# A change to a kernel

A Trainium2 kernel in raw Bass. Each change is traced through the code before it is run; then its result is given, and at the end why.

## The inputs

From the reference program:

~~~python
D_MODEL = 1024
BATCH = 1
SEQ = 512
DEPTH = 1
N_GROUPS = 4
GROUP_WIDTH = D_MODEL // N_GROUPS
HEAD_DIM = 64
GROUP_HEADS = GROUP_WIDTH // HEAD_DIM
CONV_CH = GROUP_WIDTH
CONV_WIDTH = 3
NSA_HEADS = GROUP_HEADS
CMP_LEN = 32
CMP_STRIDE = 16
SLC_LEN = 64
N_SLC = 16
WINDOW = 512
CMP_HIDDEN = GROUP_WIDTH
MLA_HEADS = GROUP_HEADS
Q_LORA = 3 * GROUP_WIDTH // 4
KV_LORA = GROUP_WIDTH // 2
NOPE_DIM = HEAD_DIM
ROPE_DIM = HEAD_DIM // 2
V_DIM = HEAD_DIM
ROPE_THETA = 10000.0
SB_HEADS = GROUP_HEADS
N_BUCKETS = 32
MAX_DISTANCE = 128
D_FF = 4 * D_MODEL
Q_BLOCK = 128
EPS = 1e-6
A_SIZES = [CONV_CH] * 3
NSA_SIZES = [NSA_HEADS * HEAD_DIM] + [HEAD_DIM] * 6 + [3 * NSA_HEADS]
MLA_SIZES = [Q_LORA, KV_LORA, ROPE_DIM]
SB_SIZES = [SB_HEADS * HEAD_DIM] * 3
IN_SIZES = A_SIZES + NSA_SIZES + MLA_SIZES + SB_SIZES
IN_COLS = sum(IN_SIZES)
f32 = jnp.float32
MEM_LEN = 256
HG_HEADS = 4
HG_KEY_DIM = 128
HG_VAL_DIM = 128
HG_KW = HG_HEADS * HG_KEY_DIM
HG_CHUNK = 64
def setup_inputs(seed=0):
    out = dict(first_inputs(seed))
    for name, value in second_inputs(seed + 1).items():
        if name != "x":
            out[name + "_2"] = value
    return out
def setup_inputs(seed=0):
    import zlib
    import numpy as np
    out = dict(_drawn_inputs(seed))
    spreads = {}
    factors = {'conv_b': 6.658,
     'nsa_q_norm': 8.0,
     'nsa_k_norm': 8.0,
     'mla_q_a_norm': 7.111,
     'mla_kv_norm': 5.164,
     'mla_q_norm': 7.855,
     'mla_k_norm': 7.165,
     'out_norm_w': 3.592,
     'norm2_w': 3.543,
     'norm_mix_2': 8.0,
     'lower_bounds_2': 8.0,
     'hg_norm_2': 8.0,
     'attn_sink_2': 8.0,
     'norm_mem_2': 8.0,
     'norm_mem_kv_2': 8.0,
     'norm_ffn_2': 20.468,
     'conv_b_2': 56.433,
     'final_norm_2': 8.039}
    for name, (base, spread) in spreads.items():
        noise = np.random.default_rng([zlib.crc32(name.encode()), seed]).standard_normal(out[name].shape)
        drawn = base * np.exp(spread * noise) if base else spread * noise
        out[name] = __import__('jax').numpy.asarray(drawn.astype(out[name].dtype))
    for name, factor in factors.items():
        out[name] = (out[name] * factor).astype(out[name].dtype)
    return out
~~~

## The kernel

This version passes the check below. Parts that the changes do not touch are left out, as marked.

~~~python
import math
from contextlib import ExitStack
import numpy as np
import concourse.bass as bass
from concourse import mybir
ALU = mybir.AluOpType
ACT = mybir.ActivationFunctionType
AX_X = mybir.AxisListType.X
F32 = mybir.dt.float32
F32R = mybir.dt.float32r
I32 = mybir.dt.int32
U32 = mybir.dt.uint32
P = 128
S = 512
D = 1024
TT = S // P
KT = D // P
EPS = 1e-6
MASKED = -1e30
NO_KEY = 1e28
SLOTS = 3
SLOT = 2048
PAIRS = 2
PART = 1024
# ... lines 25 to 32 left out
def make_consts():
# ... lines 34 to 38 left out
    row, col = np.arange(P)[:, None], np.arange(P)[None, :]
# ... lines 40 to 75 left out
    at, where = 0, {}
# ... lines 77 to 93 left out
def two_blocks(nc, A, out):
    consts, where, _ = make_consts()
    ctx = ExitStack()
    with ctx:
        def sb(name, cols, dt=F32):
            return ctx.enter_context(nc.sbuf_tensor(name, [P, cols], dt))
        def sem(name):
            return ctx.enter_context(nc.semaphore(name))
# ... lines 102 to 120 left out
        col_at, at = {}, 0
# ... lines 122 to 124 left out
        def col(name, i=0, rows=slice(0, P)):
            return col_sb[rows, col_at[name] + i:col_at[name] + i + 1]
        ring = sb("ring", SLOTS * SLOT)
        res = sb("res", KT * S)
        w_high = sb("w_high", PAIRS * PART, F32R)
        w_low = sb("w_low", PAIRS * PART, F32R)
        with nc.sbuf_tensor("mem_high", [P, KT * S], F32) as mem_high, \
                nc.sbuf_tensor("mem_low", [P, KT * S], F32) as mem_low:
            pass
        act_high = sb("act_high", KT * S, F32R)
        act_low = sb("act_low", KT * S, F32R)
# ... lines 136 to 155 left out
        bank = [ctx.enter_context(nc.psum_tensor(f"bank{i}", [P, S], F32)) for i in range(8)]
# ... lines 157 to 168 left out
        x_in = [sem(f"x_in{half}") for half in range(2)]
# ... lines 170 to 177 left out
        w_split = sem("w_split")
# ... lines 179 to 182 left out
        tile_filled = sem("tile_filled")
# ... lines 184 to 236 left out
        def link(eng, who, ins):
            own[who][0] += 1
            ins.then_inc(own[who][1], 1)
# ... lines 240 to 248 left out
        def wide(name, w, c0, r0=0, cols=256):
# ... lines 250 to 299 left out
        def slot(name):
            s = load_at[name] % SLOTS
            return ring[:, s * SLOT:(s + 1) * SLOT]
# ... lines 303 to 320 left out
        def slot_ready(eng, name):
            i = load_at[name]
            eng.wait_ge(slot_in[i % SLOTS], 16 * sum(parts_of[j] for j in range(i % SLOTS, i + 1, SLOTS)))
        tiles, tile_at, bank_at = [], {}, {}
# ... lines 325 to 328 left out
        def plan(name, who, load_name=None, ends=False, in_bank=None):
# ... lines 330 to 340 left out
        w_parts, w_part_at = [], {}
        def split(name, load_name, c0, cols=P, last=None):
            w_part_at[name] = len(w_parts)
            w_parts.append((load_name, c0, cols, last or name))
            released[load_at[load_name]] = ("split", len(w_parts))
        for k in range(KT):
# ... lines 347 to 378 left out
        for i in range(4):
            plan(f"m{i}", "act", "mem", i == 3)
# ... lines 381 to 395 left out
        plan("s_v1", "dve", in_bank=4)
# ... lines 397 to 401 left out
        for m in range(8):
            plan(f"memk{m}", "act", f"mkv{m // 2}", m % 2 == 1)
        use_banks(4, 6)
        for i in range(4):
            plan(f"memv{i}", "dve", f"mkv{4 + i}", True)
# ... lines 407 to 413 left out
        def plan_down(name):
            for m in range(KT):
                plan(f"{name}{m}", "dve", in_bank=m if m >= 4 else None)
        used = [0]
        def split_rows(name, load_name, n, tile_name):
            for k in range(n):
                if k < n - 2:
                    used[0] += 1
                split(f"{name}{k}", f"{load_name}{k // 2}", (k % 2) * D, D, used[0] if k < n - 2 else f"{tile_name}7")
        plan_down("dn")
        split("cq0", "m_q", 0)
        split("cq1", "m_q", P, 108)
        split("ckv", "m_kv", 0)
        split("nv", "m_kv", P)
        split("kcvc", "n_k", 0)
        split("kskw", "n_k", P)
        for t in ("n_q", "a_c", "a_u", "a_b", "s_q", "s_k", "s_v"):
# ... lines 431 to 436 stand in the diff
        split_rows("wd", "down", 32, "dn")
        for h in range(4):
            plan(f"qa{h}", "dve", f"p{10 + h // 2}", h % 2 == 1)
        plan("ka", "dve")
        plan("va", "dve", "p12", True)
        use_banks(0, 1)
        for h in range(4):
# ... lines 444 to 448 left out
        for h in range(4):
            plan(f"v{h}", "act", f"p{6 + h // 2}", h % 2 == 1)
            plan(f"vt{h}", "dve", in_bank=bank_at[f"v{h}"])
# ... lines 452 to 473 left out
        for h in range(4):
            split(f"qa{h}", f"p{10 + h // 2}", (h % 2) * P)
        split("ka", "p12", 0)
        split("va", "p12", P)
        for n, first in (("qr", 0), ("z", 2), ("v", 6), ("g", 8)):
            for h in range(8 if n == "z" else 4):
                split(f"{n}{h}", f"p{first + h // 2}", (h % 2) * P)
        for m in range(8):
            for n in ("ga", "gr"):
                split(f"{n}{m}", f"{n}{m // 2}", (m % 2) * P)
        for n, load_name in (("mx", "mix"), ("memq", "mem_q"), ("memo", "mem_o")):
            for m in range(8):
                split(f"{n}{m}", f"{load_name}{m // 2}", (m % 2) * P)
        for i in range(11):
            for n in ("g2_", "u2_"):
                for j in range(2):
                    split(f"{n}{2 * i + j}", f"{n}{i}", j * P)
# ... lines 491 to 497 left out
        def open_tile(eng, name):
            if tile_before[name]:
                taken(eng, tile_before[name])
            return bank[bank_at[name]]
        def filled(eng, name):
            eng.wait_ge(tile_filled, tile_at[name] + 1)
            return bank[bank_at[name]]
        def wait_released(eng, i):
            kind, value = released[i]
            eng.wait_ge({"tile": tile_filled, "split": w_split, "cmp": cmp_read}[kind], value)
        def raw_part(name):
# ... lines 509 to 514 stand in the diff
        in_pairs = [name for name in part_names if name not in LAST_PARTS]
        pair_at = {name: i for i, name in enumerate(in_pairs)}
        def part(buf, name):
            cols = min(w_parts[w_part_at[name]][2], P)
            if name in LAST_PARTS:
                return (last_high if buf is w_high else last_low)[:, :].rearrange("p (k c) -> p k c", c=cols)
            at = (pair_at[name] % PAIRS) * PART
            return buf[:, at:at + KT * cols].rearrange("p (k c) -> p k c", c=cols)
        next_part = {"act": 0, "pool": 0, "dve": w_part_at["wo0"]}
        def round_weights(eng, upto):
            while next_part["act"] <= w_part_at[upto]:
                i = next_part["act"]
                name = part_names[i]
# ... lines 528 to 534 stand in the diff
                nc.scalar.activation(part(w_high, name), raw_part(name), ACT.Copy).then_inc(w_rounded, 1)
                next_part["act"] += 1
        PHASE_ENDS = ("s_v1", "wd31", "gr7", "we21")
        def ahead(eng, name):
            i = min(w_part_at[name] + PAIRS, *(w_part_at[e] for e in PHASE_ENDS if w_part_at[e] >= w_part_at[name]))\
                if name not in PHASE_ENDS else w_part_at[name]
            round_weights(eng, part_names[i])
        def low_ahead(eng, name):
            i = w_part_at[name]
            split_on_dve(eng, min(i + PAIRS, *(w_part_at[e] for e in PHASE_ENDS if w_part_at[e] >= i), len(w_parts) - 1))
        def split_on_dve(eng, upto):
            while next_part["dve"] <= upto:
# ... lines 547 to 549 left out
                if name == "wo0":
                    eng.wait_ge(w_split, i)
                nc.vector.tensor_tensor(part(w_low, name), raw_part(name), part(w_high, name).bitcast(F32),
                                        ALU.subtract).then_inc(w_split, 1)
                next_part["dve"] += 1
        def split_weights(eng, upto):
            while next_part["pool"] <= w_part_at[upto]:
                i = next_part["pool"]
                name = part_names[i]
                eng.wait_ge(w_rounded, i + 1)
                nc.gpsimd.tensor_tensor(part(w_low, name), raw_part(name), part(w_high, name).bitcast(F32),
                                        ALU.subtract).then_inc(w_split, 1)
                next_part["pool"] += 1
# ... lines 563 to 596 left out
        add_norm("cq", [ar(CQ), ar(CQ + 1)[lo]], [ones, ones[lo]], P, S, 192, [
            (ar(CQ), ar(CQ), col("qa"), (0, P)), (ar(CQ + 1)[lo], ar(CQ + 1)[lo], col("qa", 1, lo), (0, 64))])
        add_norm("ckv", [ar(CKV)], [ones], P, S, P, [(ar(CKV), ar(CKV), col("kvn"), (0, P))])
        add_norm("kskw", [ar(KSKW)], [blk64], P, S, 64, [
            (ar(KS2)[lo], ar(KSKW)[lo], col("kn12", 0, lo), (0, 64)),
            (ar(KW2)[lo], ar(KSKW)[hi], col("kn12", 0, hi), (64, P))])
        def add_out_norm(g):
            add_norm(f"y{g}", [yt(2 * g), yt(2 * g + 1)], [ones, ones], P, S, 256,
                     [(yt(2 * g + i), yt(2 * g + i), col("onw", 2 * g + i), (0, P)) for i in range(2)])
        for i in range(2):
            add_norm(f"q{i}", [ar(AQ + i)], [blk64], P, S, 64, [
                (query(2 * i)[lo], ar(AQ + i)[lo], col("qn", 0, lo), (0, 64)),
                (query(2 * i + 1)[lo], ar(AQ + i)[hi], col("qn", 0, hi), (64, P))])
        r96 = slice(0, 96)
        for t, base, gain in (("mk", MK, "mkn"), ("mq", MQ, "mqn")):
            for h in range(4):
                if (t, h) == ("mq", 3):
                    add_out_norm(0)
                add_norm(f"{t}{h}", [ar(base + h)[r96]], [ones[r96, r96]], 96, S, 96,
                         [(ar(base + h)[r96], ar(base + h)[r96], col(gain, 0, r96), (0, 96))])
        add_norm("kc", [kc_raw[lo, 0:N_CMP]], [ones[lo, 0:64]], 64, N_CMP, 64, [
            (kc[lo, 0:N_CMP], kc_raw[lo, 0:N_CMP], col("kn0", 0, lo), (0, 64))])
# ... lines 619 to 678 left out
        def fin_square(eng, k):
# ... lines 680 to 683 left out
            nc.scalar.activation(ar(8 + k), xt(k), ACT.Copy, scale=col("fin", k)).then_inc(fin_gained, 1)
# ... lines 685 to 691 left out
        def fin_sums(eng, src, first=False, last=False):
            if first:
                taken(eng, "d2n0")
            for t in range(TT):
                ins = nc.tensor.matmul(bank[bank_at["d2n0"]][:, t:t + 1], src[:, t * P:(t + 1) * P], ones[:, 0:1],
                                       start=first and t == 0, stop=last and t == TT - 1)
            if last:
                ins.then_inc(fin_ss, 1)
        def fin_turn(eng, half, t, ks):
# ... lines 701 to 705 left out
            for k in ks:
                eng.wait_ge(fin_gained, 4 * half + k + 1)
                ins = nc.tensor.transpose(b[:, k * P:(k + 1) * P], ar(8 + 4 * half + k)[:, t * P:(t + 1) * P], ident)
            if KT // 2 - 1 in ks:
                ins.then_inc(fin_mm, 1)
# ... lines 711 to 715 left out
        acc = ctx.enter_context(nc.sbuf_tensor("acc", [P, S], F32))
# ... lines 717 to 770 left out
        def mix_high_again(eng, k):
            eng.wait_ge(mix_tmp, k + 1)
            nt_free(eng, "va", k)
            nc.scalar.activation(nt(k)[0], ar(12 + k), ACT.Copy).then_inc(mix_high, 1)
        def mix_low_again(eng, k):
            high, low = nt(k)
            eng.wait_ge(mix_high, k + 1)
            nc.vector.tensor_tensor(low, ar(12 + k), high.bitcast(F32), ALU.subtract).then_inc(mix_low, 1)
        def gained_high(eng, name, k, last_tile=None):
# ... lines 780 to 782 left out
            nc.scalar.activation(nt(k)[0], src(k), ACT.Copy, scale=col(gain, k)).then_inc(big_high, 1)
        def gained_low(eng, name, k):
            src, _, gain, _ = bigs[big_at[name]]
            high, low = nt(k)
# ... lines 787 to 814 left out
        def part_round(eng, name):
            src, (high, _) = splits[split_src_at[name]]
            nc.scalar.activation(high, src, ACT.Copy).then_inc(part_high, 1)
        def part_rest(eng, name):
            src, (high, low) = splits[split_src_at[name]]
            eng.wait_ge(part_high, split_src_at[name] + 1)
            nc.vector.tensor_tensor(low, src, high.bitcast(F32), ALU.subtract).then_inc(part_out, 1)
        def in_parts(eng, name):
            eng.wait_ge(part_out, split_src_at[name] + 1)
        def round_hidden(eng, name, parts, n, before, up, ready=None, then=None):
# ... lines 825 to 894 left out
        def scores(eng, u):
# ... lines 896 to 911 left out
            elif kind == "gqa":
                k0 = key_tiles(u)[0] * P
# ... lines 914 to 926 left out
        def shift(eng, u):
# ... lines 928 to 942 left out
            else:
                k0 = (key_tiles(u)[0] - qt + 1) * P
                add = const("band")[:, k0:k0 + w]
            ins = nc.vector.tensor_tensor_reduce(prob_of(u), b[:, 0:w], add, -scale, NO_KEY, ALU.add, ALU.min, nm)
            if kind == "gqa":
                link(eng, "dve", ins)
                ins = nc.vector.tensor_tensor(nm, nm, nsink[:, h:h + 1], ALU.min)
            ins.then_inc(score_sh, 1)
# ... lines 951 to 963 left out
        def normalise(eng, u):
# ... lines 965 to 972 left out
            if kind in ("cmp", "slc", "win"):
                g = 12 * qt + 3 * h + ("cmp", "slc", "win").index(kind)
                ins = nc.vector.tensor_scalar(prob_of(u), prob_of(u), inv, gates[:, g:g + 1], ALU.mult, ALU.mult)
            else:
                ins = nc.vector.tensor_scalar(prob_of(u), prob_of(u), inv, None, ALU.mult)
            ins.then_inc(prob_out, 1)
# ... lines 979 to 989 left out
        def copy_turned(eng, u):
# ... lines 991 to 997 left out
            else:
                nc.scalar.activation(dst, src, ACT.Copy).then_inc(trans_act, 1)
# ... lines 1000 to 1031 left out
        def take_heads(eng, u, dst):
            eng.wait_ge(pv_mm, u + 1)
            g = out_group(u)
            if units[u][0] == "mem":
                for m in range(2):
                    nc.scalar.activation(dst[m], bank[OUT_BANK[m]][:, :], ACT.Copy).then_inc(head_out, 1)
            else:
                nc.scalar.activation(dst, bank[OUT_BANK[g % 2]][:, :], ACT.Copy).then_inc(head_out, 1)
        def attend_pe(eng, u0, u1, ahead_by=3, between=None):
# ... lines 1041 to 1051 left out
        def attend_act(eng, u0, u1, pair_end, between=None):
# ... lines 1053 to 1065 left out
        def attend_dve_early(eng, u0, u1, between=None):
# ... lines 1067 to 1078 left out
        def attend_dve(eng, u0, u1, between=None):
# ... lines 1080 to 1130 left out
        def stick_log(eng, h, kt):
# ... lines 1132 to 1136 left out
            nc.scalar.activation(z, stick_bank(n)[:, 0:ST_W[kt]], ACT.Copy).then_inc(sb_zs, 1)
# ... lines 1138 to 1160 left out
        def take_stick(eng, hp):
            eng.wait_ge(sb_o, 2 * hp + 2)
            nc.scalar.activation(yt(6 + hp), bank[OUT_BANK[hp]][:, :], ACT.Copy).then_inc(head_out, 1)
        QH, FG, VR, GR, QA = 0, 4, 12, 16, 20
# ... lines 1165 to 1173 left out
        low, one_low, low_e = cols2[:, 0:8], cols2[:, 8:16], cols2[:, 16:32]
# ... lines 1175 to 1249 left out
        def rec_scan(eng, g):
# ... lines 1251 to 1254 left out
            if g % 2 == 0:
                ins = nc.vector.tensor_tensor_scan(s, carry[0], s, 0.0, ALU.mult, ALU.add)
            else:
                ins = nc.vector.tensor_tensor_scan(s[:, ::-1], carry[1][:, ::-1], s[:, ::-1], 0.0,
                                                   ALU.mult, ALU.add)
            ins.then_inc(sum_out, 1)
# ... lines 1261 to 1294 left out
        def rec_copy_keys(eng, g):
# ... lines 1296 to 1298 left out
            nc.scalar.activation(G_KEYT[:, 0:3 * P], bank[2][:, 0:3 * P], ACT.Copy).then_inc(keys_sb, 1)
# ... lines 1300 to 1309 left out
        def rec_states(eng, g):
# ... lines 1311 to 1315 left out
            for i in (1, 2):
                d = 4 * (g % 2) + key_chunk(g % 2, i)
                ins = nc.vector.scalar_tensor_tensor(st[:, i * P:(i + 1) * P], st[:, (i - 1) * P:i * P],
# ... lines 1319 to 1322 left out
            ins.then_inc(states_out, 1)
        def level_sub(eng, g, n):
# ... lines 1325 to 1333 left out
            nc.gpsimd.tensor_tensor(G_X[e % N_X].rearrange("p (b w) -> p b w", w=2 * w), s,
                                    s[:, :, mid_at:mid_at + 1].to_broadcast([P, S // (2 * w), 2 * w]),
                                    ALU.subtract).then_inc(level_diff, 1)
        def level_exps(eng, g, n):
            e = LEVELS * g + n
            eng.wait_ge(level_diff, e + 1)
            for half, sign in zip(halves(G_X[e % N_X], n, g % 2), (1.0, -1.0)):
                ins = nc.scalar.activation(half, half, ACT.Exp, scale=sign)
            ins.then_inc(level_exp, 1)
        def level_mul(eng, g, n):
            e = LEVELS * g + n
            eng.wait_ge(level_exp, e + 1)
            for half, by in zip(halves(G_X[e % N_X], n, g % 2), (ar(QH + g // 2), G_KEY[g % 2])):
                other = halves(by, n, g % 2)[0 if by is not G_KEY[g % 2] else 1]
                ins = nc.vector.tensor_tensor(half, half, other, ALU.mult)
            ins.then_inc(level_in, 1)
# ... lines 1350 to 1356 left out
        def block_keep(eng, g, i):
# ... lines 1358 to 1362 left out
            for at in range(0, P, 2 * w):
                keys, qs = slice(at + w * d, at + w * d + w), slice(at + w * (1 - d), at + w * (1 - d) + w)
                ins = nc.scalar.activation(dst[keys, :, qs], src[keys, :, qs], ACT.Copy)
            ins.then_inc(level_act, 1)
# ... lines 1367 to 1379 left out
        def level_keep(eng, g, i):
# ... lines 1381 to 1384 left out
            if i == 0:
                if g >= 2:
                    eng.wait_ge(rec_mm, g // 2)
                ins = nc.vector.tensor_tensor(dst, src, ident.unsqueeze(1).to_broadcast([P, TT, P]), ALU.mult)
            else:
                eng.wait_ge(level_out, DVE_LEVELS * g + i)
                mask = const(f"lv{'fb'[g % 2]}{i - 1}").bitcast(U32).unsqueeze(1).to_broadcast([P, TT, P])
                ins = nc.vector.copy_predicated(dst, mask, src)
            ins.then_inc(level_out, 1)
        def rec_values(eng, h):
# ... lines 1395 to 1399 left out
            for c in range(TT):
# ... lines 1401 to 1406 left out
                for n, (a, b) in enumerate(terms):
# ... lines 1408 to 1423 left out
        def rec_gate(eng, h):
            eng.wait_ge(rec_rb, h + 1)
            o = ar(QH + h)
            link(eng, "dve", nc.vector.scalar_tensor_tensor(o, o, col("hgn", h), in_rb[:, :], ALU.mult, ALU.mult))
            nc.vector.tensor_tensor(o, o, ar(GR + h), ALU.mult).then_inc(rec_gated, 1)
        nt_high, nt_low = mem_high[:, :], mem_low[:, :]
        mem_k1 = nt_low[:, 0:2 * D]
        mem_v1 = [ar(i) for i in (24, 25, 28, 29)]
        mem_rb = acc[:, 256:512]
        mem_k_dram = nc.dram_tensor("mem_k_dram", [P, 2 * D], F32).ap()
        mem_v_dram = nc.dram_tensor("mem_v_dram", [P, 2 * D], F32).ap()
        mem_sq = sem("mem_sq")
# ... lines 1436 to 1441 stand in the diff
        STICK_TURN_AT = (5, 9)
        MEM_KEY_AT = [13 + 43 * i // 32 for i in range(32)]
# ... lines 1444 to 1449 stand in the diff
            return mem_raw_pair(k // 2)[:, 256 * (k % 2):256 * (k % 2 + 1)]
        def mem_square(k):
            return ar(SQT, 4)[:, 256 * k:256 * (k + 1)]
        x_tok = ar(16, 8).rearrange("p (t d) -> p t d", d=D)
        hot_sb = ar(26, 4)[0:33, 0:STRIP + FWD]
        rel_rep = ar(31)[0:33].rearrange("b (h p) -> b h p", p=P)
        stage_strip, stage_fwd = prob_t[:, 0:STRIP], prob[0:N_CMP, 0:FWD]
# ... lines 1457 to 1460 left out
        def rows_of(name, src, i=0, c0=0):
            r = col_at[name] + i
            n, w = src.shape
            column_loads.append((row_stage[r % P:r % P + n, r // P, c0:c0 + w], src))
        def vector(name, v, i=0, c0=0):
            rows_of(name, v.rearrange("(a p) -> a p", a=1), i, c0)
# ... lines 1467 to 1472 left out
        for c0 in (0, 64):
            vector("qn", A["nsa_q_norm"][0], 0, c0)
            vector("kn0", A["nsa_k_norm"][0, 0], 0, c0)
            vector("kn12", A["nsa_k_norm"][0, 1 + c0 // 64], 0, c0)
# ... lines 1477 to 1491 left out
        by_tile("nmkv", A["norm_mem_kv_2"][0])
# ... lines 1493 to 1504 left out
        def _(eng):
            def fetch_input(half):
                ds = slice(half * S, (half + 1) * S)
                eng.dma_start(x_tok[:, :, ds], A["x"][0].rearrange("(t p) d -> p t d", p=P)[:, :, ds]).then_inc(x_in[half], 16)
# ... lines 1509 to 1531 left out
        def _(eng):
# ... lines 1533 to 1537 left out
            split_weights(eng, "cq1")
            eng.wait_ge(x_in[1], 16)
            eng.dma_start(hot_sb, A["hot"]).then_inc(hot_in, 16)
            split_weights(eng, "ckv")
            eng.dma_start(const_sb[:, SHARED:SHARED + b1_cols],
                          A["consts"][:, SHARED:SHARED + b1_cols]).then_inc(const1_in, 16)
            for h in range(4):
# ... lines 1545 to 1549 left out
                split_weights(eng, ("kcvc", "n_q0", "n_q1", "a_c0")[h])
# ... lines 1551 to 1559 left out
                ).then_inc(bias_in, 16)
            split_weights(eng, "a_u1")
            for k in range(8):
                eng.wait_ge(mem_sq, k // 2 + 1)
                a = acc[:, 0:256]
                ins = nc.gpsimd.tensor_tensor(a, a, mem_square(k), ALU.add) if k else \
                    nc.gpsimd.tensor_copy(a, mem_square(0))
# ... lines 1567 to 1576 stand in the diff
            big_sum(eng, "ffn1")
            eng.wait_ge(tile_filled, tile_at["wo0"] + 1)
            eng.wait_ge(big_out, 16)
            eng.dma_start(const_sb[:, SHARED:SHARED + b2_cols],
                          A["consts"][:, SHARED + b1_cols:SHARED + b1_cols + b2_cols]).then_inc(const2_in, 16)
            eng.dma_start(pos_i.bitcast(I32), A["positions_2"].to_broadcast([P, S])).then_inc(pos_in, 16)
            big_sum(eng, "mix")
# ... lines 1584 to 1591 left out
            c0 = where["carryf"][0]
            eng.dma_start(rb[:, :], A["consts"][:, c0:c0 + 2 * S]).then_inc(carry_in, 16)
# ... lines 1594 to 1605 left out
            big_sum(eng, "mem")
            big_sum(eng, "ffn2")
        @block.tensor
        def _(eng):
            eng.wait_ge(const_in, 16)
            def turn_input(k):
# ... lines 1612 to 1615 left out
                last.then_inc(tile_filled, 1)
# ... lines 1617 to 1621 left out
            nc.tensor.transpose(bank[7][0:P, 0:KT], row_stage[0:KT, 0, :], ident[0:KT, 0:KT]).then_inc(cols_turned, 1)
            def features(name, rows=P, big=None, parts=None, ks=range(KT)):
                if 0 in ks:
                    open_tile(eng, name)
                    eng.wait_ge(w_split, w_part_at[name] + 1)
                b = bank[bank_at[name]]
                high, low = part(w_high, name), part(w_low, name)
                for k in ks:
# ... lines 1630 to 1636 left out
                    passes = ((high, a_high), (high, a_low), (low, a_high))
                    for n, (w, a) in enumerate(passes):
                        last = nc.tensor.matmul(b[0:rows, :], w[:, k, 0:rows], a, start=k == 0 and n == 0,
                                                stop=k == KT - 1 and n == 2)
                    if name in LAST_TILES and k < KT - 1:
                        last.then_inc(nt_read, 1)
                if KT - 1 in ks:
                    last.then_inc(tile_filled, 1)
            def turn_tokens(eng, name, from_tile, src):
# ... lines 1646 to 1649 left out
                last.then_inc(tile_filled, 1)
            def features_whole(name, load_name, c0, w=S, src=None, big=None):
                b = open_tile(eng, name)
                slot_ready(eng, load_name)
                sl = slot(load_name)
                for k in range(KT):
                    if big:
                        big_ready(eng, big, k)
                    last = nc.tensor.matmul(b[:, 0:w], sl[:, k * 256 + c0:k * 256 + c0 + P], src(k),
                                            start=k == 0, stop=k == KT - 1)
                last.then_inc(tile_filled, 1)
            def down(name, hidden_name, parts, n, between=None):
                banks = [open_tile(eng, f"{name}{m}") if m < 4 else bank[m] for m in range(KT)]
                def step(k, m):
                    (a_high, a_low), w = nt(k % 8), [part(x, f"{parts}{k}")[:, m, :] for x in (w_high, w_low)]
                    for p, (w_, a) in enumerate(((w[0], a_high), (w[0], a_low), (w[1], a_high))):
                        ins = nc.tensor.matmul(banks[m][:, :], w_, a, start=k == 0 and p == 0,
                                               stop=k == n - 1 and p == 2)
                    return ins
                for k in range(n):
                    in_parts(eng, f"{hidden_name}{k}")
                    eng.wait_ge(w_split, w_part_at[f"{parts}{k}"] + 1)
# ... lines 1672 to 1675 left out
                for m in range(KT):
                    step(n - 2, m)
                    step(n - 1, m).then_inc(tile_filled, 1)
                    if between:
                        between(m)
            def bias_tables(h, kind):
# ... lines 1682 to 1685 left out
                for i in range(2):
                    b = open_tile(eng, f"{kind}{h}{i}")
                    nc.tensor.matmul(b[0:rows, 0:w], rel_rep[:, h, 0:rows], hot_sb[:, y0 + i * w:y0 + (i + 1) * w],
                                     start=True, stop=True).then_inc(tile_filled, 1)
            sl = slot("small")
            wkv = sl[:, WKV_AT:WKV_AT + S].rearrange("p (h c) -> p h c", c=P)
            def latent_queries(h):
# ... lines 1693 to 1697 left out
                nc.tensor.matmul(b[0:96, :], sl[0:64, 384 + 96 * h:480 + 96 * h], ar(CQ + 1)[0:64], start=False,
                                 stop=True).then_inc(tile_filled, 1)
            def latent_keys(h):
# ... lines 1701 to 1703 left out
                nc.tensor.matmul(b[0:64, :], sl[:, WKV_AT + P * h:WKV_AT + P * h + 64], ar(CKV), start=True,
                                 stop=True).then_inc(tile_filled, 1)
            def latent_values(i):
# ... lines 1707 to 1711 left out
                last.then_inc(tile_filled, 1)
# ... lines 1713 to 1721 left out
            def turn_memory():
                slot_ready(eng, "mem")
                mem_tok = slot("mem").rearrange("p (t d) -> p t d", d=D)
                for i in range(4):
# ... lines 1726 to 1729 left out
                    last.then_inc(tile_filled, 1)
            def features_and_compress(name, kv, half):
# ... lines 1732 to 1746 left out
                last.then_inc(tile_filled if half else cmp_read, 1)
# ... lines 1748 to 1774 left out
            last.then_inc(tile_filled, 1)
# ... lines 1776 to 1813 left out
            nc.tensor.matmul(b[:, 0:256], ones, acc[:, 0:256], start=True, stop=True).then_inc(tile_filled, 1)
# ... lines 1815 to 1828 left out
            last.then_inc(tile_filled, 1)
# ... lines 1830 to 1839 left out
            last.then_inc(tile_filled, 1)
# ... lines 1841 to 1844 left out
            normed(eng, "kc")
            def mem_pair(eng, u):
                is_key = u < 32
                name = f"memk{u // 4}" if is_key else f"memv{u // 8 - 4}"
                load_name = f"mkv{u // 8}"
                k0 = 2 * (u % 4)
                if u % (4 if is_key else 8) == 0:
# ... lines 1852 to 1870 stand in the diff
                    features(f"s_v{u // 4}", ks=range(2 * (u % 4), 2 * (u % 4) + 2))
                if u in STICK_TURN_AT:
                    i = STICK_TURN_AT.index(u)
                    turn_tokens(eng, f"svt{i}", f"s_v{i}", sv_raw[i])
                if u in MEM_KEY_AT:
                    mem_pair(eng, MEM_KEY_AT.index(u))
                if STICK_AT <= u < STICK_AT + TT:
                    if u < STICK_AT + 2:
                        taken(eng, f"memk{6 + u - STICK_AT}")
                    stick_score(eng, 0, u - STICK_AT)
            attend_pe(eng, 0, N_B1, ahead_by=2, between=mem_key_pair)
            for h in range(4):
# ... lines 1883 to 1891 left out
                if h == 3:
                    for piece in range(60, 64):
                        mem_pair(eng, piece)
# ... lines 1895 to 1927 left out
            def half_tile(eng, u):
                before = gqa_tile(u, 3)
                if before and before[0] == "v":
# ... lines 1931 to 1936 left out
                    last.then_inc(tile_filled, 1)
# ... lines 1938 to 1944 left out
            def att_branch(m, k):
                if k == 0:
                    open_tile(eng, f"att{m}")
                    slot_ready(eng, f"ba{m // 2}")
                at = 256 * k + (m % 2) * P
                ins = nc.tensor.matmul(bank[bank_at[f"att{m}"]][:, :], slot(f"ba{m // 2}")[:, at:at + P], ar(QA + k),
                                       start=k == 0, stop=k == 3)
                if k == 3:
                    ins.then_inc(tile_filled, 1)
# ... lines 1954 to 1967 left out
            def rec_branch(m, k):
# ... lines 1969 to 1973 left out
                ins = nc.tensor.matmul(bank[bank_at[f"rec{m}"]][:, :], slot(f"br{m // 4}")[:, at:at + P], ar(QH + k),
                                       start=k == 0, stop=k == 3)
                if k == 3:
                    ins.then_inc(tile_filled, 1)
# ... lines 1978 to 2022 left out
        def _(eng):
# ... lines 2024 to 2090 left out
            take("memss", mem_rb, w=256, func=ACT.Ln, scale=1.0 / D, bias=eps_col)
            taken(eng, "memss")
            nc.scalar.activation(mem_rb, mem_rb, ACT.Exp, scale=-0.5).then_inc(mem_factor, 1)
# ... lines 2094 to 2120 left out
            norm_factor(eng, "y0")
            taken(eng, "kc")
            norm_squares(eng, "kc")
            norm_factor(eng, "mq3")
            norm_factor(eng, "kc")
            ahead(eng, "s_k1")
            def take_mem_k(eng, u):
# ... lines 2128 to 2133 stand in the diff
            take_mem_k(eng, N_B1)
            for h in range(4):
                if h + 1 < 4:
                    for kt in range(TT):
# ... lines 2138 to 2144 stand in the diff
                    take_stick(eng, 0)
                    norm_squares(eng, "y2")
                if h == 2:
                    normed(eng, "y1")
                    for k in range(4):
                        part_round(eng, f"y{k}")
            round_weights(eng, "wo1")
# ... lines 2152 to 2162 left out
            def big_norm(name, tile_name, parts=None, keep_ahead=False, then=None):
                for k in range(KT):
                    if keep_ahead:
                        ahead(eng, f"{tile_name}{k}")
                    if k == 6 and parts:
                        round_weights(eng, parts)
                    taken(eng, f"{tile_name}{k}")
                    big_square(eng, name, k)
                if then:
                    round_weights(eng, then)
                big_factor(eng, name)
            def big_norm_behind(name, tile_name, first):
                for k in range(KT - 1):
# ... lines 2176 to 2178 left out
                for k in range(KT - 1):
# ... lines 2180 to 2182 left out
                gained_high(eng, name, KT - 1, f"{tile_name}7")
                big_square(eng, name, KT - 1)
# ... lines 2185 to 2207 left out
            for k in range(6):
                if k == 4:
                    round_weights(eng, "qa0")
# ... lines 2211 to 2220 left out
            round_weights(eng, "qa1")
# ... lines 2222 to 2227 left out
            for k in range(KT):
# ... lines 2229 to 2239 left out
            def out_of_tile(eng, u):
# ... lines 2241 to 2246 left out
                elif name[0] == "v":
                    if i >= 2:
                        eng.wait_ge(tile_filled, tile_at[f"vt{i - 2}"] + 1)
# ... lines 2250 to 2270 left out
            def rec_take(h):
                eng.wait_ge(rec_mm, h + 1)
                nc.scalar.activation(ar(QH + h), bank[6][:, :], ACT.Copy).then_inc(rec_out, 1)
# ... lines 2274 to 2342 left out
        def _(eng):
# ... lines 2344 to 2353 left out
            nc.vector.tensor_copy(col_sb[:, 0:KT], bank[7][:, 0:KT]).then_inc(cols_out, 1)
# ... lines 2355 to 2440 left out
            nc.vector.tensor_copy(col_sb[:, KT:], bank[7][:, KT:ncol]).then_inc(cols_out, 1)
# ... lines 2442 to 2509 left out
            take("vc", vc[0:N_CMP, 64:P], N_CMP, 64)
            eng.wait_ge(mem_factor, 1)
            def normalise_memory(eng, u):
                if u in (4, 8):
                    take_normed(f"s_v{u // 4 - 1}", sv_raw[u // 4 - 1])
                if u - 1 in STICK_TURN_AT:
                    i = STICK_TURN_AT.index(u - 1)
# ... lines 2517 to 2527 stand in the diff
                if h + 1 < 4:
                    stick_softplus(eng, h + 1)
                stick_shift(eng, h)
                take(f"memv{h}", mem_v1[h])
                if h == 1:
                    norm_apply(eng, "y1")
# ... lines 2534 to 2538 left out
            split_on_dve(eng, w_part_at["wo1"])
# ... lines 2540 to 2547 left out
            def add_and_split(name, tile_name):
                for k in range(KT - 1):
                    add_to_residual(f"{tile_name}{k}", k)
                    low_ahead(eng, f"{tile_name}{k}")
                for k in range(KT - 2):
# ... lines 2553 to 2585 left out
            def low_exponents():
                link(eng, "dve", dve.tensor_tensor(mx, lb[:, :, 0, :], lb[:, :, 1, :], ALU.max))
                dve.tensor_tensor(e[:, :, 0, :], lb[:, :, 0, :], mx, ALU.subtract)
                dve.tensor_tensor(e[:, :, 1, :], lb[:, :, 1, :], mx, ALU.subtract).then_inc(low_dve, 1)
            def low_bounds():
# ... lines 2591 to 2593 left out
                link(eng, "dve", dve.tensor_tensor(low.rearrange("p (d h) -> p d h", h=4), mx, e[:, :, 0, :], ALU.mult))
                link(eng, "dve", dve.tensor_scalar(one_low, low, -1.0, 1.0, ALU.mult, ALU.add))
# ... lines 2596 to 2639 left out
            def forget(g):
                taken(eng, f"z{g}")
                f = ar(FG + g)
                dve.tensor_scalar(f, f, one_low[:, g:g + 1], low[:, g:g + 1], ALU.mult, ALU.add).then_inc(f_out, 1)
# ... lines 2644 to 2743 left out
            for m in range(8):
                b = filled(eng, f"memq{m}")
                eng.wait_ge(big_rb, big_at["mem"] + 1)
# ... lines 2747 to 2820 left out
~~~

## The check

Each version is built for the chip and then run in the instruction-level simulator with its race detector on. The run must end, and the outputs must be finite and agree with the reference within bounds. A version can fail by a data race, a semaphore race, a deadlock, NaN or inf, wrong values, a read of memory that it has not written, or a refusal by the build. The simulator fills memory that was never written with NaN and refuses most reads of bytes that still belong to an earlier tile.

## Change 1, to the kernel above

~~~diff
--- before.py
+++ after.py
@@ -431,6 +431,11 @@
             for i in range(2):
                 split(f"{t}{i}", t, P * i)
         for m in range(8):
+            split(f"memk{m}", f"mkv{m // 2}", (m % 2) * P)
+        for i in range(4):
+            for half in range(2):
+                split(f"memv{i}{'ab'[half]}", f"mkv{4 + i}", half * PART, 256, ("mem", 2 * i + half + 1))
+        for m in range(8):
             split(f"wo{m}", f"out{m // 2}", (m % 2) * P)
         for m in range(32):
             split(f"up{m}", f"up{m // 2}", (m % 2) * P)
@@ -509,6 +514,8 @@
             load_name, c0, cols, _ = w_parts[w_part_at[name]]
             if cols == D:
                 return slot(load_name)[:, c0:c0 + D].rearrange("p (k c) -> p k c", c=P)
+            if cols == 256:
+                return slot(load_name)[:, c0:c0 + PART].rearrange("p (k c) -> p k c", c=P)
             return slot(load_name).rearrange("p (k c) -> p k c", c=256)[:, :, c0:c0 + cols]
         LAST_PARTS = ("wd31", "we21")
         part_names = list(w_part_at)
@@ -528,7 +535,9 @@
                 slot_ready(eng, w_parts[i][0])
                 if name not in LAST_PARTS and pair_at[name] >= PAIRS:
                     last = w_parts[w_part_at[in_pairs[pair_at[name] - PAIRS]]][3]
-                    if isinstance(last, int):
+                    if isinstance(last, tuple):
+                        eng.wait_ge(mem_used, last[1])
+                    elif isinstance(last, int):
                         eng.wait_ge(hidden_used, last)
                     else:
                         filled(eng, last)
@@ -1436,6 +1445,9 @@
         mem_sum = sem("mem_sum")
         mem_factor = sem("mem_factor")
         mem_normed = sem("mem_normed")
+        mem_rounded = sem("mem_rounded")
+        mem_rest = sem("mem_rest")
+        mem_used = sem("mem_used")
         mem_k_stored = sem("mem_k_stored")
         mem_v_stored = sem("mem_v_stored")
         mem_back = sem("mem_back")
@@ -1444,6 +1456,8 @@
         STICK_AT = 58
         def mem_t(k):
             return nt_high[:, 2 * D + 256 * k:2 * D + 256 * (k + 1)]
+        def mem_parts(k):
+            return act_high[:, 256 * k:256 * (k + 1)], act_low[:, 2 * D + 256 * k:2 * D + 256 * (k + 1)]
         def mem_raw_pair(i):
             return ar((CQ, CQ + 1, CKV, KSKW)[i])
         def mem_raw(k):
@@ -1567,10 +1581,11 @@
                 if k < 7:
                     link(eng, "pool", ins)
             ins.then_inc(mem_sum, 1)
-            split_weights(eng, "s_v1")
+            split_weights(eng, "memv0a")
             taken(eng, "memk7")
             eng.dma_start(mem_k_dram, mem_k1).then_inc(mem_k_stored, 16)
             for h in range(4):
+                split_weights(eng, f"memv{h + 1}a" if h < 3 else "memv3b")
                 taken(eng, f"memv{h}")
                 eng.dma_start(mem_v_dram.rearrange("p (t d) -> p t d", d=D)[:, :, 256 * h:256 * h + 256],
                               mem_v1[h].rearrange("p (t c) -> p t c", c=256)).then_inc(mem_v_stored, 16)
@@ -1852,19 +1867,36 @@
                     open_tile(eng, name)
                     if u == 32:
                         eng.wait_ge(sb_zs, TT)
-                    slot_ready(eng, load_name)
                     if u == 0:
-                        eng.wait_ge(mem_normed, 8)
-                b, sl = bank[bank_at[name]], slot(load_name)
-                for k in (k0, k0 + 1):
-                    if is_key:
-                        at = k * 256 + (u // 4 % 2) * P
-                        ins = nc.tensor.matmul(b[:, 0:256], sl[:, at:at + P], mem_t(k), start=k == 0, stop=k == KT - 1)
-                    else:
-                        t = u // 4 % 2
-                        ins = nc.tensor.matmul(b[:, t * 256:(t + 1) * 256], mem_t(k)[:, t * P:(t + 1) * P],
-                                               sl[:, k * 256:(k + 1) * 256], start=k == 0, stop=k == KT - 1)
-                if u % (4 if is_key else 8) == (3 if is_key else 7):
+                        eng.wait_ge(mem_rest, 8)
+                b = bank[bank_at[name]]
+                if is_key:
+                    if k0 == 0:
+                        eng.wait_ge(w_split, w_part_at[name] + 1)
+                    w_h, w_l = part(w_high, name), part(w_low, name)
+                    for k in (k0, k0 + 1):
+                        a_h, a_l = mem_parts(k)
+                        for n, (w, a) in enumerate(((w_h, a_h), (w_h, a_l), (w_l, a_h))):
+                            ins = nc.tensor.matmul(b[:, 0:256], w[:, k, :], a, start=k == 0 and n == 0,
+                                                   stop=k == KT - 1 and n == 2)
+                    if k0 == 6:
+                        ins.then_inc(tile_filled, 1)
+                    return
+                piece = u % 8
+                half, t = piece // 4, piece // 2 % 2
+                part_name = f"{name}{'ab'[half]}"
+                if piece % 4 == 0:
+                    eng.wait_ge(w_split, w_part_at[part_name] + 1)
+                w_h, w_l = (part(x, part_name).rearrange("p k c -> p (k c)") for x in (w_high, w_low))
+                for at in (2 * (piece % 2), 2 * (piece % 2) + 1):
+                    a_h, a_l = (a[:, t * P:(t + 1) * P] for a in mem_parts(4 * half + at))
+                    for n, (a, w) in enumerate(((a_h, w_h), (a_h, w_l), (a_l, w_h))):
+                        ins = nc.tensor.matmul(b[:, t * 256:(t + 1) * 256], a, w[:, at * 256:(at + 1) * 256],
+                                               start=(piece, at, n) == (0, 0, 0),
+                                               stop=piece == 7 and (at, n) == (3, 2))
+                if piece == 3:
+                    ins.then_inc(mem_used, 1)
+                if piece == 7:
                     ins.then_inc(tile_filled, 1)
             def mem_key_pair(eng, u):
                 if u < 8:
@@ -2128,6 +2160,13 @@
                 if u - 2 in MEM_KEY_AT[3::4]:
                     m = MEM_KEY_AT[3::4].index(u - 2)
                     take(f"memk{m}", mem_k1[:, 256 * m:256 * (m + 1)], w=256)
+                    round_weights(eng, f"memk{m + 2}" if m < 6 else f"memv0{'ab'[m - 6]}")
+                if u in range(9, 13):
+                    for k in (2 * u - 18, 2 * u - 17):
+                        eng.wait_ge(mem_normed, k + 1)
+                        nc.scalar.activation(mem_parts(k)[0], mem_t(k), ACT.Copy).then_inc(mem_rounded, 1)
+                if u in (11, 12):
+                    round_weights(eng, f"memk{u - 11}")
                 if STICK_AT + 2 <= u < STICK_AT + 2 + TT:
                     stick_log(eng, 0, u - STICK_AT - 2)
             attend_act(eng, 0, N_B1, pair_end_b1, take_mem_k)
@@ -2138,7 +2177,11 @@
                         stick_log(eng, h + 1, kt)
                 if h in (1, 2):
                     norm_factor(eng, f"y{h}")
+                if h + 1 < 4:
+                    round_weights(eng, f"memv{h + 1}a")
                 stick_exps(eng, h)
+                if h + 1 < 4:
+                    round_weights(eng, f"memv{h + 1}b")
                 if h == 0:
                     norm_squares(eng, "y1")
                 if h == 1:
@@ -2517,11 +2560,15 @@
                     b = filled(eng, f"svt{i}")
                     nc.vector.tensor_copy(sv[:, :, i * P:(i + 1) * P], b[:, :].rearrange("p (t c) -> p t c", c=P))\
                         .then_inc(taken_dve, 1)
-                if u not in range(8, 12):
-                    return
-                for k in (2 * u - 16, 2 * u - 15):
-                    nc.vector.scalar_tensor_tensor(mem_t(k), mem_raw(k), col("nmkv", k), mem_rb, ALU.mult, ALU.mult)\
-                        .then_inc(mem_normed, 1)
+                if u in range(8, 12):
+                    for k in (2 * u - 16, 2 * u - 15):
+                        nc.vector.scalar_tensor_tensor(mem_t(k), mem_raw(k), col("nmkv", k), mem_rb, ALU.mult,
+                                                       ALU.mult).then_inc(mem_normed, 1)
+                if u in range(9, 13):
+                    for k in (2 * u - 18, 2 * u - 17):
+                        eng.wait_ge(mem_rounded, k + 1)
+                        high, low = mem_parts(k)
+                        nc.vector.tensor_tensor(low, mem_t(k), high.bitcast(F32), ALU.subtract).then_inc(mem_rest, 1)
             attend_dve_early(eng, 0, N_B1, normalise_memory)
             stick_softplus(eng, 0)
             for h in range(4):
~~~

### Trace

1. The diff, hunk by hunk.
- Part list: adds `memk0..7` (128 columns) and `memv0a..memv3b` (256 columns, last `("mem", 2*i+half+1)`) between `s_v1` and `wo0`.
- `raw_part`: new branch for 256-column parts.
- `round_weights`: a tuple waits on `mem_used`.
- New semaphores `mem_rounded`, `mem_rest`, `mem_used`.
- `mem_parts(k)`: views of `act_high` and `act_low`.
- Pool: more `split_weights` calls, up to `memv3b`.
- PE `mem_pair`: three passes on rounded parts, banks of `memk*`/`memv*`; `slot_ready` goes, `mem_normed` becomes `mem_rest`.
- ACT `take_mem_k`: rounds memory tiles and weights; the `h` loop rounds `memv*`.
- DVE: writes the low memory parts.

2. Part shapes. For `memv0b`, `c0 = PART = 1024`, so `raw_part` gives columns 1024:2048 of the slot viewed as 8 x 128. `part` takes `min(256, P) = 128` and gives 8 x 128 in one 1024-column pair slot. PE flattens it and takes `at*256:(at+1)*256` for `at` 0..3, against `mem_parts(4*half + at)`. Old row k sat at `k*256`; k = 5 was 1280 = 1024 + 256, which is `at` = 1 of half b. The shapes and indices agree.

3. Does `mem_parts` overlap live data? `mem_high`/`mem_low` are allocated and freed just before `act_high`/`act_low`, so they lie on the same bytes. `mem_t(k)` is high 2048..4095 and `mem_k1` is low 0..2047. The new high parts are high 0..2047 and the new low parts low 2048..4095, so the four are disjoint. The remaining reader of the old contents is `features(f"s_v{u // 4}")` for u < 8. DVE takes `s_v1` at u = 8 before the first `mem_normed` increment, and ACT waits `mem_normed >= k + 1` before writing high. DVE writes low after `mem_rounded`. That overlap is ordered.

4. Memory tile chain. At u = 8 DVE writes k = 0, 1. At u = 9 ACT rounds k = 0, 1 and DVE writes k = 2, 3, then low 0, 1 after `mem_rounded >= 1, 2`. At u = 12 DVE finishes low 6, 7, giving `mem_rest` 8. PE piece 0 is at `MEM_KEY_AT[0] = 13` and waits for 8. Each link has its producer. `high.bitcast(F32)` matches existing use, and the DVE and ACT operands are all SBUF.

5. Key weights. `memk0` follows `s_v0` in its pair slot and waits for its tile; `memk1` follows `s_v1`. They are rounded at u = 11, 12. Piece 3 is at 13 + 129//32 = 17, so ACT takes `memk0` at u = 19 and then rounds `memk2`, whose predecessor `memk0` is filled; PE needs `memk2` from piece 8, at 13 + 10 = 23. The last, piece 31, is at 13 + 41 = 54; `memk7` is taken at 56 and `memv0b` rounded. `memv0a` was rounded after `memk6`. The sixteen added parts keep the parity of later pair slots.

6. Does the released ring slot stay safe without `slot_ready` on PE? `split` sets `released[...] = ("split", n)`. Pool's low part waits `w_rounded >= i + 1`, and ACT rounds after `slot_ready`, so `w_split` covers both readers of the raw slot. PE waits on `w_split`. This closes. The load order itself is in lines left out.

7. `w_split` hand-over. Pool goes to `memv0a`, then in h = 0..3 to `memv1a`, `memv2a`, `memv3a`, `memv3b`. The next part is `wo0`, where DVE starts after `w_split >= i`. The count is continuous provided Pool gets there.

8. Reuse of pair slots for values: are enough `mem_used` increments made? The waits come from `eng.wait_ge(mem_used, last[1])`, where `last` belongs to the part two places earlier:
- `memv1a` follows `memv0a`: waits for 1.
- `memv1b` follows `memv0b`: waits for 2.
- `memv2a` follows `memv1a`: waits for 3.
- `memv2b`: 4. `memv3a`: 5. `memv3b`: 6. `wo0`: 7. `wo1`: 8.

The only increment is `if piece == 3: ins.then_inc(mem_used, 1)`. At piece 7 the instruction increments `tile_filled` alone. The semaphore is new in this change, so no untouched left-out line can increment it. Four value tiles give a maximum of 4, while the numbering `2*i + half + 1` expects 8.

9. Running it by hand. `memv0` piece 3 brings `mem_used` to 1, and `memv1a` is rounded. `memv0` piece 7 adds nothing. `memv1b` needs 2; `memv1` piece 3 uses only `memv1a`, so PE reaches it and brings 2. `memv1b` is rounded and `memv1` ends with `tile_filled`. In h = 1 ACT calls `round_weights(eng, "memv2a")` and needs 3. The third increment is `memv2` piece 3. Before `memv2` piece 0 PE executes `eng.wait_ge(w_split, w_part_at["memv2a"] + 1)`. That `w_split` value comes from Pool, which waits `w_rounded` for `memv2a`, which comes from the very ACT instruction waiting for 3. The circle is ACT `mem_used` -> PE `w_split` -> Pool `w_rounded` -> ACT.

10. Could another reading break the circle? `memv2a` is a tuple case, so neither `hidden_used` nor `filled` is used instead. Parts are rounded strictly in list order, so ACT cannot skip it. Even past this point, `wo0` would ask for 7 of at most 4. Nothing closes it.

11. Value accumulation. `start` is true only for piece 0, at 0, n 0, while t = 1 writes columns 256..511 of the same bank. The Trainium skill's PSUM page states that the first `first_mm` clears the whole bank's bits, so later columns find clear bits and overwrite. The sums would be right.

12. Weighing. Buffers, shapes, the normalisation chain and the accumulation flags hold in the printed lines. The missing count at piece 7 is certain on every schedule and stops ACT, Pool and PE at `memv2a`, before any output is complete. The forecast is that the kernel never ends: a deadlock.

Verdict before the run: it deadlocks (chance of passing: 3 in 100).

### Result

The version deadlocked.

~~~text
DeadlockException: Deadlock detected!
simulate(): machine quiescent with 54 timeline(s) still parked — deadlock:
  core 0 I-10115: parked on SemWait { wait: SyncWait { sync_type: semaphore, id: 224, ant_name: Some("mem_used"), wait_mode: sem_ge_imm, wait_value: Some(2), wait_reg: None }, receive_overhead_ns: 8 }
  core 0 I-13225: parked on SemWait { wait: SyncWait { sync_type: semaphore, id: 174, ant_name: Some("sb_l"), wait_mode: sem_ge_imm, wait_value: Some(9), wait_reg: None }, receive_overhead_ns: 7 }
[cut]
~~~

## Trying a fix

Step 8 found the fault: only `piece == 3` increments `mem_used`. The message's wait for 2 is ACT rounding `memv1b`, one part before step 9's stop; the `sb_l` waiter's engine is not named and the list is cut. Half b needs its existing signal, `tile_filled`.

~~~diff
--- before.py
+++ after.py
@@ -435,5 +435,5 @@
         for i in range(4):
             for half in range(2):
-                split(f"memv{i}{'ab'[half]}", f"mkv{4 + i}", half * PART, 256, ("mem", 2 * i + half + 1))
+                split(f"memv{i}{'ab'[half]}", f"mkv{4 + i}", half * PART, 256, f"memv{i}" if half else ("mem", i + 1))
         for m in range(8):
             split(f"wo{m}", f"out{m // 2}", (m % 2) * P)
~~~

Half a now waits for counts 1 to 4 of `mem_used`, which the four `piece == 3` instructions supply. Half b waits for `tile_filled` of its own tile, raised at piece 7, including before `wo1`. The risk is a hidden second fault: `part_round` for `y0` to `y3` runs at h = 2, likely into the first half of `act_high`, where `mem_parts` still serves later value tiles. That leaves the outcome near even. Chance of passing: 50 in 100.

The patched version failed with a data race.

~~~text
RaceCondition: Single-core race (core 0)
READ(act_high) without proper synchronization with prior op WRITE(act_high) which is Activation instruction #325, but this READ is only synchronized with Activation instructions through #323.
Prior Instruction I-10235 : ACT Activation wait:S[nrm_out]>=16 out=[dt.float32r@act_high_set:[[4096, 128], [1, 512]]] in=[dt.float32@arena_set:[[16384, 128], [1, 512]], 0, 1, 0] func=ActivationFunctionType.Copy  update:S[part_high]++1
Current Instruction I-2696 :  PE Matmult wait:S[w_split]>=35 out=[dt.float32@bank6_set:[[512, 128], [1, 256]]] in=[dt.float32r@w_high_set:[[2048, 128], [1, 256]], dt.float32r@act_high_set:[[4096, 128], [1, 128]]] start_tensor_calc=True stop_tensor_calc=False tile_size=(128, 128) tile_position=(0, 0) 
~~~

### A second try, on top of the first

The first fault is gone: the run passes `memv1b`, and another fault that it hid now shows. The message names an ACT copy of 512 columns into `act_high`, counted on `part_high`, against a PE read of 128 columns there after `w_split` reaches 35. The writer is `part_round`, called at h = 2 for `y0` to `y3`. Counting the printed `split` calls, with none likely among the left-out lines, `memv3a` is the thirty-fifth part. Change 1 put the high parts into columns 0 to 2047, likely the destinations of `y0` to `y3`; the old code kept memory in columns 2048 to 4095 until its last value matmul. A repair must keep the long-lived parts there. The normalised tiles are now read only by the rounding and the subtraction, so exchanging the two halves suffices, with no new wait.

~~~diff
--- before.py
+++ after.py
@@ -1456,7 +1456,7 @@
         STICK_AT = 58
         def mem_t(k):
-            return nt_high[:, 2 * D + 256 * k:2 * D + 256 * (k + 1)]
+            return nt_high[:, 256 * k:256 * (k + 1)]
         def mem_parts(k):
-            return act_high[:, 256 * k:256 * (k + 1)], act_low[:, 2 * D + 256 * k:2 * D + 256 * (k + 1)]
+            return tuple(x[:, 2 * D + 256 * k:2 * D + 256 * (k + 1)] for x in (act_high, act_low))
         def mem_raw_pair(i):
             return ar((CQ, CQ + 1, CKV, KSKW)[i])
~~~

The high parts now sit where the old kernel's PE reads of memory were safe. `mem_t` is last read at u = 12, before the `y` parts, and both halves are first overwritten after `s_v1` is filled. No space is added. The remaining risk is `act_low`: its upper half now lives until `memv3` ends, and left-out lines may place low parts of `y` there. The symmetric views of `nt` make a collision there unlikely. Chance of passing: 80 in 100.

The patched version passed the check.

The run confirms both repairs together: the count and the exchanged halves. It shows no collision on the upper half of `act_low`, where the second forecast guessed at left-out lines. The patch cures both faults, adds no wait, and keeps the three passes and every part. Two sentences of the tries are too strong. Half b did not strictly need `tile_filled`, since a second count after its last read would serve too. A repair also need not keep the long-lived parts in the upper columns: ordering the `part_round` writes after the last read of `memv3` would remove the race too, if PE can reach that read without those writes, directly or through another engine, and without work that ACT owes after them. The exchange was not run without the first patch, and the patched version was not run on a chip.

## Why change 1 failed

The rule for the count comes from the code: a wait needs enough increments that do not depend on anything the waiter does after the wait. With none at piece 7 of `memv0`, the second increment is the one at piece 3 of `memv1`. ACT, in `h == 0`, rounds `memv1b` before it reaches the `stick_log(eng, 2, kt)` calls. PE likely never gets to `memv1` piece 3 because it depends on that stick work; the PE schedule is left out. Before the change the value weights were read straight from the ring slot, so no pair slot had to come free for them.

The rule for the second fault is that a moved buffer must be free until its last reader, not only at its first write, or the later writer must be ordered after that reader. Before the change PE read `mem_t` in columns 2048 to 4095, away from what `part_round` writes for `y0` at h = 2. The change kept the low parts out of the lower columns but put the high parts there, and nothing orders that write after the reads of `memv3`. The columns of the `y0` parts stand in left-out lines; that they are the lower ones is inferred from the race and from the run that passed after the exchange.

A chip would hang on the count too, since the Trainium skill's page "Debugging Trainium Hangs" lists unsatisfiable semaphore waits as a cause.

The trace in hindsight. The forecast of a deadlock was right. Step 8 decided it: one increment per value tile against a numbering of two. Step 9 is false at "`memv1b` is rounded" and at "PE reaches it"; it assumed that PE reaches `memv1` piece 3, which rested on left-out lines. What it builds on that is false too: `memv1` does not end, and ACT never calls for `memv2a` or waits for 3. Step 12 is false at "stops ACT, Pool and PE at `memv2a`": the stop comes at `memv1b`.

The trace named no second fault, and the first try's run showed one. Step 3 compared the new high parts with the earlier readers of those columns and with the other memory buffers, but not with later writers, though the `part_round` call for `y0` to `y3` at h = 2 is printed. Step 12 is therefore also false in counting the buffers among what holds.

To carry over. When a change adds a semaphore whose wait values are computed from a numbering of parts, count the increments that the last reader of each part makes. Then place the first unmet wait against the other work that its engine still owes. When it also places data in a shared buffer, follow the later writers of those columns up to the data's last read.
